# A change to a kernel

A Trainium2 kernel in Tile. Each change is traced through the code before it is run; then its result is given, and at the end why.

## The inputs

From the reference program:

~~~python
D_MODEL = 1024
BATCH = 1
SEQ = 1024
DEPTH = 2
N_MIXERS = 2
EXPAND = 2
E = EXPAND * D_MODEL
A_HEADS = 4
A_DH = E // A_HEADS
A_CONV = 4
QKV_BLOCK = 4
CHUNK = 64
B_CONV = 3
PLE_DIM = 256
N_A = (DEPTH + 1) // 2
N_B = DEPTH // 2
ALPHA = (2.0 * DEPTH) ** 0.25
BETA = (8.0 * DEPTH) ** -0.25
LN_EPS = 1e-5
GN_EPS = 1e-6
kernel_name = "hybrid_mlstm_shortconv_deepnorm"
_drawn_inputs = setup_inputs
def setup_inputs(seed: int = 0) -> dict:
    key = jax.random.key(seed)
    ks = jax.random.split(key, 24)
    nrm = jax.random.normal
    f32 = jnp.float32
    return {
        "x": nrm(ks[0], (BATCH, SEQ, D_MODEL), f32),
        "p": nrm(ks[1], (DEPTH, BATCH, SEQ, PLE_DIM), f32),
        "a_w_in": nrm(ks[2], (N_A, D_MODEL, 3 * E + 2 * A_HEADS), f32) * D_MODEL ** -0.5,
        "a_conv_w": nrm(ks[3], (N_A, A_CONV, E), f32) * A_CONV ** -0.5,
        "a_conv_b": 0.01 * nrm(ks[4], (N_A, E), f32),
        "a_w_q": nrm(ks[5], (N_A, E // QKV_BLOCK, QKV_BLOCK, QKV_BLOCK), f32) * QKV_BLOCK ** -0.5,
        "a_w_k": nrm(ks[6], (N_A, E // QKV_BLOCK, QKV_BLOCK, QKV_BLOCK), f32) * QKV_BLOCK ** -0.5,
        "a_w_v": nrm(ks[7], (N_A, E // QKV_BLOCK, QKV_BLOCK, QKV_BLOCK), f32) * QKV_BLOCK ** -0.5,
        "a_b_i": 0.1 * nrm(ks[8], (N_A, A_HEADS), f32),
        "a_b_f": jnp.linspace(3.0, 6.0, A_HEADS, dtype=f32)[None, :] + 0.1 * nrm(ks[9], (N_A, A_HEADS), f32),
        "a_gn_w": 1.0 + 0.02 * nrm(ks[10], (N_A, E), f32),
        "a_skip": 1.0 + 0.02 * nrm(ks[11], (N_A, E), f32),
        "a_w_out": nrm(ks[12], (N_A, E, D_MODEL), f32) * (E ** -0.5) * BETA,
        "b_w_in": nrm(ks[13], (N_B, D_MODEL, 4 * E), f32) * D_MODEL ** -0.5,
        "b_conv_w": nrm(ks[14], (N_B, B_CONV, E), f32) * B_CONV ** -0.5,
        "b_w_out": nrm(ks[15], (N_B, E, D_MODEL), f32) * (E ** -0.5) * BETA,
        "ln_g": 1.0 + 0.02 * nrm(ks[16], (DEPTH, D_MODEL), f32),
        "ln_b": 0.02 * nrm(ks[17], (DEPTH, D_MODEL), f32),
        "ple_w": nrm(ks[18], (DEPTH, PLE_DIM, D_MODEL), f32) * PLE_DIM ** -0.5,
        "ple_gate_w": nrm(ks[19], (DEPTH, D_MODEL, D_MODEL), f32) * D_MODEL ** -0.5,
    }
def setup_inputs(seed=0):
    import zlib
    import numpy as np
    out = dict(_drawn_inputs(seed))
    spreads = {}
    factors = {'a_conv_b': 8.0, 'a_b_i': 64.0, 'a_gn_w': 47.093, 'a_skip': 43.168}
    for name, (base, spread) in spreads.items():
        noise = np.random.default_rng([zlib.crc32(name.encode()), seed]).standard_normal(out[name].shape)
        drawn = base * np.exp(spread * noise) if base else spread * noise
        out[name] = __import__('jax').numpy.asarray(drawn.astype(out[name].dtype))
    for name, factor in factors.items():
        out[name] = (out[name] * factor).astype(out[name].dtype)
    return out
~~~

## The kernel

This version passes the check below.

~~~python
import math
from contextlib import ExitStack
import concourse.bass as bass
import concourse.tile as tile
from concourse import mybir
from concourse._compat import with_exitstack
F32 = mybir.dt.float32
F32R = mybir.dt.float32r
AF = mybir.ActivationFunctionType
ALU = mybir.AluOpType
P = 128
HALF = 512
SEQ = 1024
DM = 1024
E = 2048
HEADS = 4
CTH = 4
ALPHA = 4.0 ** 0.25
LN_EPS = 1e-5
GN_EPS = 1e-6
FAR = 1.0e30
SLOTS = 98
WARM = 10
GATE_WAITS = (1, 2, 3)
EARLY = "XXOXXO"
PACE = 2.2
AHEAD = {"load": 6, "split": 4}
ATTN = {"load": 4, "split": 2}
@with_exitstack
def trunk(ctx: ExitStack, tc: tile.TileContext, I, out: bass.AP):
    nc = tc.nc
    cp = ctx.enter_context(tc.tile_pool(name="const", bufs=1))
    sl = ctx.enter_context(tc.tile_pool(name="slots", bufs=SLOTS))
    sm = ctx.enter_context(tc.tile_pool(name="small", bufs=4))
    ps = ctx.enter_context(tc.tile_pool(name="psum", bufs=8, space=bass.MemoryType.PSUM))
    dr = ctx.enter_context(tc.tile_pool(name="scratch", bufs=1, space=bass.MemoryType.DRAM))
    count = [0]
    part = ["a"]
    def slot(dt=F32):
        count[0] += 1
        return sl.tile([P, HALF], dt, tag="s", name=f"{part[0]}_{count[0]}")
    def bank(dt=F32):
        count[0] += 1
        return ps.tile([P, HALF], dt, tag="p", name=f"P{part[0]}_{count[0]}")
    def small(shape, tag):
        count[0] += 1
        return sm.tile(shape, F32, tag=tag, name=f"{tag}{count[0]}")
    def const(shape, name):
        return cp.tile(shape, F32, name=name)
    mm = nc.tensor.matmul
    def split(src, hi_on, lo_on):
        hi, lo = slot(F32R), slot(F32R)
        if hi_on == "act":
            nc.scalar.copy(hi, src)
        else:
            nc.vector.tensor_copy(hi, src)
        (nc.vector if lo_on == "dve" else nc.gpsimd).tensor_tensor(
            out=lo, in0=src, in1=hi.bitcast(F32), op=ALU.subtract)
        return hi, lo
    def cols(j, n=P):
        return slice(j * n, (j + 1) * n)
    def three(acc, lhs, rhs, first, last):
        (lh, ll), (rh, rl) = lhs, rhs
        mm(acc, lh, rh, start=first, stop=False)
        mm(acc, lh, rl, start=False, stop=False)
        mm(acc, ll, rh, start=False, stop=last)
    xcdram = dr.tile([16, 2, P, HALF], F32, name="xcdram")
    ydram = dr.tile([16, 2, P, HALF], F32, name="ydram")
    mdram = dr.tile([32, P], F32, name="mdram")
    x2dram = dr.tile([8, 2, P, HALF], F32, name="x2dram")
    stream = []
    WA, WB = I["wa"], I["wb"]
    for h in range(HEADS):
        nx, no = 0, 0
        for what in EARLY + "O" * (CTH - EARLY.count("O")):
            if what == "X":
                stream += [("wx", WA[CTH * h + nx, j]) for j in range(2)]
                nx += 1
            else:
                for n in (1, 2):
                    stream += [("wa", WA[16 * n + CTH * h + no, j]) for j in range(2)]
                no += 1
    for h in range(2):
        for c in range(2):
            for k in range(16):
                if c == 0:
                    stream.append(("ya", ydram[k, h]))
                stream.append(("woa", I["woa"][cols(k), cols(c, HALF)]))
    for h in range(2):
        for c in range(8):
            stream += [("wga", I["wga"][c, j]) for j in range(2)]
    for c in range(16):
        for n in (1, 2, 3, 0):
            stream += [("wb", WB[16 * n + c, j]) for j in range(2)]
    for h in range(2):
        for c in range(2):
            for k in range(16):
                stream.append(("wob", I["wob"][cols(k), cols(c, HALF)]))
    for h in range(2):
        for c in range(8):
            stream += [("wgb", I["wgb"][c, j]) for j in range(2)]
    raws, splits = {}, {}
    pos = {"raw": 0, "split": 0, "take": 0}
    ahead = {"load": 4, "split": 2}
    def fetch_one(i):
        if i not in raws:
            raws[i] = slot()
            nc.sync.dma_start(raws[i], stream[i][1])
    def split_one(i):
        fetch_one(i)
        if i not in splits:
            splits[i] = split(raws[i], "act", "dve")
            raws[i] = None
    def prepare(n):
        while pos["split"] < min(pos["take"] + n, len(stream)):
            split_one(pos["split"])
            pos["split"] += 1
    def take(kind):
        i = pos["take"]
        assert stream[i][0] == kind, (stream[i][0], kind)
        prepare(1 + ahead["split"])
        pos["take"] += 1
        while pos["raw"] < min(i + 1 + ahead["load"], len(stream)):
            fetch_one(pos["raw"])
            pos["raw"] += 1
        got = splits[i]
        splits[i] = None
        return got
    def take2(kind):
        return [take(kind), take(kind)]
    def step(gen, n=1):
        return all([next(gen, "end") != "end" for _ in range(n)])
    def drain(gen):
        for _ in gen:
            pass
    xsplit = [[None] * 2 for _ in range(8)]
    def load_x(k, h):
        raw = slot()
        nc.sync.dma_start(raw, I["xt"][cols(k), cols(h, HALF)])
        xsplit[k][h] = split(raw, "act", "dve")
    part[0] = "start"
    warm = cp.tile([P, HALF], mybir.dt.bfloat16, name="warm")
    nc.vector.memset(warm, 0.0)
    acc = bank()
    for n in range(WARM):
        mm(acc, warm[:, :P], warm, start=(n == 0), stop=(n == WARM - 1))
    split_one(0)
    load_x(0, 0)
    split_one(2)
    for k in (1, 2, 3):
        load_x(k, 0)
    split_one(1)
    load_x(4, 0)
    split_one(3)
    for k in (5, 6, 7):
        load_x(k, 0)
    pos["split"] = 4
    cpack = const([P, sum(n for _, n in PACK)], "cpack")
    gpack = slot()[:, :320]
    where = {}
    for key, n in PACK:
        o = sum(m for _, m in PACK[:len(where)])
        where[key] = cpack[:, o:o + n]
    ident, mask = where["ident"], where["mask"]
    convw = where["convw"].rearrange("p (a b) -> p a b", b=4)
    wv = where["wv"].rearrange("p (a b c) -> p a b c", b=4, c=4)
    bconvw = where["bconvw"].rearrange("p (a b) -> p a b", b=3)
    convb, gnw, skip = (where[k] for k in ("convb", "gnw", "skip"))
    lng, lnb = (where[k].rearrange("p (a b) -> p a b", b=8) for k in ("lng", "lnb"))
    triu = gpack[:, 0:128]
    wk, wq = (gpack[:, 128 + 64 * n:192 + 64 * n].rearrange("p (a b c) -> p a b c", b=4, c=4) for n in range(2))
    wgt = gpack[:, 256:320].rearrange("p (k g) -> p k g", g=8)
    for k in range(8):
        load_x(k, 1)
        if k == 3:
            nc.sync.dma_start(cpack, I["cpack"])
            nc.sync.dma_start(gpack, I["gpack"])
    ones = const([P, P], "ones")
    nc.gpsimd.memset(ones, 1.0)
    mhalf = const([P, 4], "mhalf")
    nc.gpsimd.memset(mhalf, -0.5)
    identr = cp.tile([P, P], F32R, name="identr")
    mean = cp.tile([P, P], F32R, name="mean")
    onesr = cp.tile([P, P], F32R, name="onesr")
    qk = const([P, 4, 4, 4], "qk")
    wghl = cp.tile([P, 8, 16], F32R, name="wghl")
    def prepare_constants():
        nc.vector.tensor_copy(identr, ident)
        nc.vector.tensor_copy(onesr, ones)
        nc.vector.tensor_scalar(out=mean, in0=ones, scalar1=1.0 / DM, scalar2=None, op0=ALU.mult)
        prod = slot()[:, :256].rearrange("p (h a b c) -> p h a b c", h=4, b=4, c=4)
        for hd in range(HEADS):
            nc.vector.tensor_tensor(out=prod[:, hd], in0=wq[:, hd].unsqueeze(2).to_broadcast([P, 4, 4, 4]),
                                    in1=wk[:, hd].unsqueeze(1).to_broadcast([P, 4, 4, 4]), op=ALU.mult)
            nc.vector.tensor_reduce(out=qk[:, hd], in_=prod[:, hd], axis=mybir.AxisListType.X, op=ALU.add)
        nc.vector.tensor_scalar(out=qk, in0=qk, scalar1=512.0 ** -0.5, scalar2=None, op0=ALU.mult)
        nc.vector.tensor_copy(wghl[:, :, 0:8], wgt)
        nc.vector.tensor_tensor(out=wghl[:, :, 8:16], in0=wgt, in1=wghl[:, :, 0:8].bitcast(F32), op=ALU.subtract)
    def in_groups(ws, rhs, h, mid=None):
        accs = [bank() for _ in ws]
        for k in range(8):
            if k == 4 and mid is not None:
                mid()
            for acc, w in zip(accs, ws):
                hi, lo = w[k // 4]
                three(acc, (hi[:, cols(k % 4)], lo[:, cols(k % 4)]), rhs[k][h], k == 0, k == 7)
        return accs
    def in_group(w, rhs, h, mid=None):
        return in_groups([w], rhs, h, mid)[0]
    def transposed(parts):
        got = []
        for n in range(2):
            tp = bank(F32R)
            for j in range(4):
                nc.tensor.transpose(tp[:, cols(j)], parts[j][n], identr)
            got.append(tp.bitcast(F32))
        return got
    G = {}
    def gates():
        grow = [slot()[:16, :], slot()[:16, :]]
        for h in range(2):
            acc = bank()[:16, :]
            for k in range(8):
                for n in range(2):
                    mm(acc, wghl[:, k, :], xsplit[k][h][n], start=(k == 0 and n == 0), stop=(k == 7 and n == 1))
            nc.scalar.activation(grow[h], acc, AF.Identity, bias=where["bif"][:16, 0:1])
        yield
        gp = bank()
        for t in range(8):
            nc.tensor.transpose(gp[:, t * 16:(t + 1) * 16], grow[t // 4][:, cols(t % 4)], ident[:16, :16])
        gpv = gp[:, :128].rearrange("p (t g) -> p t g", g=16)
        gt = const([P, 8, 8], "gt")
        nc.vector.tensor_copy(gt, gpv[:, :, 0:8])
        nc.vector.tensor_tensor(out=gt, in0=gt, in1=gpv[:, :, 8:16], op=ALU.add)
        gi, gf = gt[:, :, 0:4], gt[:, :, 4:8]
        shp = [P, 8, 4]
        nabs, e1, u, lf = (const(shp, n) for n in ("nabs", "e1", "u1", "lf"))
        nc.vector.scalar_tensor_tensor(out=nabs, in0=gf, scalar=-1.0, in1=gf, op0=ALU.mult, op1=ALU.min)
        nc.scalar.activation(e1, nabs, AF.Exp)
        nc.vector.tensor_scalar(out=u, in0=e1, scalar1=1.0, scalar2=None, op0=ALU.add)
        ln = const(shp, "ln")
        nc.scalar.activation(ln, u, AF.Ln)
        du = const(shp, "du")
        nc.vector.scalar_tensor_tensor(out=du, in0=u, scalar=-1.0, in1=e1, op0=ALU.add, op1=ALU.subtract)
        nc.vector.reciprocal(u, u)
        nc.vector.tensor_tensor(out=du, in0=du, in1=u, op=ALU.mult)
        nc.vector.tensor_tensor(out=ln, in0=ln, in1=du, op=ALU.subtract)
        nc.vector.scalar_tensor_tensor(out=lf, in0=gf, scalar=0.0, in1=ln, op0=ALU.min, op1=ALU.subtract)
        yield
        ap_ = bank()
        lf2 = lf.rearrange("p t h -> p (t h)")
        mm(ap_[:, 0:32], triu, lf2, start=True, stop=True)
        mm(ap_[:, 32:64], ones, lf2, start=True, stop=True)
        at = const([P, 2, 8, 4], "at")
        nc.vector.tensor_copy(at.rearrange("p a t h -> p (a t h)"), ap_[:, :64])
        aloc, tot = at[:, 0], at[:, 1]
        b = const(shp, "bs")
        nc.vector.tensor_tensor(out=b, in0=gi, in1=aloc, op=ALU.subtract)
        yield
        bp = bank()
        nc.tensor.transpose(bp[:32, :P], b.rearrange("p t h -> p (t h)"), ident)
        br = slot()[:32, :P]
        nc.vector.tensor_copy(br, bp[:32, :P])
        cm = slot()[:32, :P]
        nc.vector.tensor_tensor_scan(out=cm, data0=br, data1=br, initial=-3.0e38, op0=ALU.max, op1=ALU.max)
        yield
        clp = bank()
        mm(clp[:, :32], cm[:, P - 1:P].to_broadcast([32, P]), ident[:32, :32], start=True, stop=True)
        cl = const([P, 8, 4], "cl")
        nc.vector.tensor_copy(cl.rearrange("p t h -> p (t h)"), clp[:, :32])
        mst = const([P, 8, 4], "mst")
        nc.vector.memset(mst[:, 0, :], 0.0)
        for h in range(HEADS):
            nc.vector.tensor_tensor_scan(out=mst[:, 1:8, h], data0=cl[:, 0:7, h], data1=tot[:, 0:7, h],
                                         initial=0.0, op0=ALU.max, op1=ALU.add)
        ws = const(shp, "ws")
        nc.vector.tensor_tensor(out=ws, in0=b, in1=tot, op=ALU.add)
        et = const([P, 8, 8, 4], "et")
        for j in range(1, 8):
            if j >= 2:
                nc.vector.tensor_tensor(out=et[:, j, 0:j - 1, :], in0=et[:, j - 1, 0:j - 1, :],
                                        in1=tot[:, j - 1:j, :].to_broadcast([P, j - 1, 4]), op=ALU.add)
            nc.vector.tensor_copy(et[:, j, j - 1, :], ws[:, j - 1, :])
        yield
        msp = bank()
        mm(msp[:32, :1], mst[0:1].rearrange("p t h -> p (t h)"), ones[0:1, 0:1], start=True, stop=True)
        msc = const([32, 1], "msc")
        nc.vector.tensor_copy(msc, msp[:32, :1])
        mrow = slot()[:32, :P]
        nc.vector.tensor_scalar(out=mrow, in0=cm, scalar1=msc[:, 0:1], scalar2=None, op0=ALU.max)
        nc.sync.dma_start(mdram, mrow)
        yield
        mtp = bank()
        nc.tensor.transpose(mtp[:, :32], mrow, ident[:32, :32])
        mj = const(shp, "mj")
        nc.vector.tensor_tensor(out=mj.rearrange("p t h -> p (t h)"), in0=mtp[:, :32],
                                in1=aloc.rearrange("p t h -> p (t h)"), op=ALU.add)
        expnm = const(shp, "expnm")
        nc.scalar.activation(expnm, mj, AF.Exp, scale=-1.0)
        G.update(b=b, et=et, expnm=expnm)
    def taps(dst, src, before, weights, n):
        for d in range(1, n):
            tap = weights[:, n - 1 - d:n - d]
            nc.vector.scalar_tensor_tensor(out=dst[:, d:], in0=src[:, :HALF - d], scalar=tap,
                                           in1=dst[:, d:], op0=ALU.mult, op1=ALU.add)
            if before is not None:
                nc.vector.scalar_tensor_tensor(out=dst[:, :d], in0=before[:, HALF - d:], scalar=tap,
                                               in1=dst[:, :d], op0=ALU.mult, op1=ALU.add)
    for hd in range(HEADS):
        part[0] = "xm"
        xm = [[None] * 2 for _ in range(CTH)]
        xc = [[None] * 2 for _ in range(CTH)]
        vt = [[None] * 4 for _ in range(2)]
        qt = [[None] * 4 for _ in range(2)]
        def mix(dst, c, src, w):
            for o in range(4):
                if c == 0:
                    dst[o] = slot()
                    nc.scalar.activation(dst[o], src, AF.Copy, scale=w[:, c, o:o + 1])
                else:
                    nc.vector.scalar_tensor_tensor(out=dst[o], in0=src, scalar=w[:, c, o:o + 1], in1=dst[o],
                                                   op0=ALU.mult, op1=ALU.add)
        def conv(c, h, acc):
            ct = CTH * hd + c
            m = slot()
            nc.scalar.copy(m, acc)
            xm[c][h] = m
            cv = slot()
            nc.scalar.activation(cv, acc, AF.Identity, bias=convb[:, ct:ct + 1], scale=convw[:, ct, 3:4])
            yield 0
            taps(cv, m, xm[c][0] if h else None, convw[:, ct, :], 4)
            yield 2.2
            sg = slot()
            nc.scalar.activation(sg, cv, AF.Sigmoid)
            mix(vt[h], c, m, wv[:, hd])
            if h:
                xm[c] = None
            m = None
            yield 2.65 if c else 0
            nc.vector.tensor_tensor(out=sg, in0=cv, in1=sg, op=ALU.mult)
            nc.sync.dma_start(xcdram[ct, h], sg)
            cv = None
            yield 0.6
            hi, lo = slot(F32R), slot(F32R)
            nc.scalar.copy(hi, sg)
            mix(qt[h], c, sg, qk[:, hd])
            yield 2.65 if c else 0
            nc.gpsimd.tensor_tensor(out=lo, in0=sg, in1=hi.bitcast(F32), op=ALU.subtract)
            xc[c][h] = hi, lo
        work = []
        credit = [0.0]
        def advance():
            gen = work.pop(0)
            cost = next(gen, None)
            if cost is not None:
                work.insert(min(1, len(work)), gen)
            return cost or 0.0
        def tick():
            credit[0] = min(credit[0], 0.0) + PACE
            while work and credit[0] > 0:
                credit[0] -= advance()
        def start_conv(c, h, acc):
            cv = conv(c, h, acc)
            next(cv)
            work.append(cv)
        side = gates() if hd == 0 else iter(())
        place = [0]
        def between():
            if place[0] not in GATE_WAITS:
                step(side)
            place[0] += 1
            tick()
        ahead.update(AHEAD)
        v = []
        def finish_values(h):
            parts = []
            for o in range(4):
                parts.append(split(vt[h][o], "act", "dve"))
                vt[h][o] = None
                if o % 2:
                    yield 1.2
            for j in range(4):
                th, tl = transposed([(hi[:, cols(j)], lo[:, cols(j)]) for hi, lo in parts])
                hi, lo = slot(F32R), slot(F32R)
                nc.scalar.copy(hi, th)
                nc.scalar.copy(lo, tl)
                v.append((hi, lo))
                yield 1.2
        def queries(h):
            q = []
            for o in range(4):
                q.append(split(qt[h][o], "act", "dve"))
                qt[h][o] = None
                if o % 2:
                    yield 1.2
            state[h] = q, maxima(h), slot()
        def maxima(h):
            m = slot()
            src = mdram.rearrange("(t h) p -> h t p", h=HEADS)[hd, 4 * h:4 * h + 4, :]
            nc.sync.dma_start(m.rearrange("p (t c) -> p t c", c=P), src.unsqueeze(0).to_broadcast([P, 4, P]))
            return m
        def decay(h, s, m):
            d = slot()
            for j in range(max(s - 4 * h, 0), 4):
                jb = 4 * h + j
                if jb == s:
                    nc.vector.scalar_tensor_tensor(out=d[:, cols(j)], in0=m[:, cols(j)],
                                                   scalar=G["b"][:, s, hd:hd + 1], in1=mask,
                                                   op0=ALU.subtract, op1=ALU.add)
                    nc.scalar.activation(d[:, cols(j)], d[:, cols(j)], AF.Exp, scale=-1.0)
                else:
                    nc.scalar.activation(d[:, cols(j)], m[:, cols(j)], AF.Exp, scale=-1.0,
                                         bias=G["et"][:, jb, s, hd:hd + 1])
            return d
        def scores(h, s, q):
            lo = P * max(s - 4 * h, 0)
            acc = bank()
            for c in range(CTH):
                xh, xl = xc[c][s // 4]
                three(acc[:, lo:], (xh[:, cols(s % 4)], xl[:, cols(s % 4)]),
                      (q[c][0][:, lo:], q[c][1][:, lo:]), c == 0, c == CTH - 1)
            return acc
        def weigh(h, s, sc, d, pacc):
            lo = P * max(s - 4 * h, 0)
            nc.vector.tensor_tensor(out=d[:, lo:], in0=sc[:, lo:], in1=d[:, lo:], op=ALU.mult)
            ph, pl = slot(F32R), slot(F32R)
            nc.scalar.copy(ph[:, lo:], d[:, lo:])
            nc.vector.tensor_tensor(out=pl[:, lo:], in0=d[:, lo:], in1=ph[:, lo:].bitcast(F32), op=ALU.subtract)
            if s == 0:
                nc.gpsimd.tensor_copy(pacc, d)
            else:
                nc.gpsimd.tensor_tensor(out=pacc[:, lo:], in0=pacc[:, lo:], in1=d[:, lo:], op=ALU.add)
            return ph, pl
        hnt = [[None] * 4 for _ in range(2)]
        def norm(h, num, pacc):
            dn = bank()
            for j in range(4):
                mm(dn[:, cols(j, 4)], pacc[:, cols(j)], ones[:, :4], start=True, stop=True)
            mv = small([P, 4, 2], "mv")
            for j in range(4):
                st = small([P, 6], "st")
                nc.vector.bn_stats(st, num[j])
                nc.vector.bn_aggr(mv[:, j, :], st)
            dd = small([P, 4], "dd")
            nc.vector.tensor_copy(dd, dn[:, :16].rearrange("p (j c) -> p j c", c=4)[:, :, 0])
            r = small([P, 4], "r")
            nc.vector.scalar_tensor_tensor(out=r, in0=dd, scalar=-1.0, in1=dd, op0=ALU.mult, op1=ALU.max)
            nc.vector.tensor_tensor(out=r, in0=r, in1=G["expnm"][:, 4 * h:4 * h + 4, hd], op=ALU.max)
            nc.vector.reciprocal(r, r)
            t = small([P, 4], "t")
            nc.vector.tensor_tensor(out=t, in0=r, in1=r, op=ALU.mult)
            nc.vector.tensor_tensor(out=t, in0=t, in1=mv[:, :, 1], op=ALU.mult)
            nc.vector.tensor_scalar(out=t, in0=t, scalar1=GN_EPS, scalar2=None, op0=ALU.add)
            rs = small([P, 4], "rs")
            nc.gpsimd.tensor_tensor(out=rs, in0=t, in1=mhalf, op=ALU.pow)
            nc.vector.tensor_tensor(out=rs, in0=rs, in1=r, op=ALU.mult)
            nb = small([P, 4], "nb")
            nc.vector.scalar_tensor_tensor(out=nb, in0=mv[:, :, 0], scalar=-1.0, in1=rs, op0=ALU.mult, op1=ALU.mult)
            hns = []
            for j in range(4):
                hn = slot()
                nc.scalar.activation(hn, num[j], AF.Identity, bias=nb[:, j:j + 1], scale=rs[:, j:j + 1])
                hns.append(hn)
            yield
            hls = [split(hn, "act", "dve") for hn in hns]
            yield
            hns = None
            for c in range(CTH):
                th, tl = transposed([(hi[:, cols(c)], lo[:, cols(c)]) for hi, lo in hls])
                hnt[h][c] = slot()
                nc.scalar.copy(hnt[h][c], th)
                nc.vector.tensor_tensor(out=hnt[h][c], in0=tl, in1=hnt[h][c], op=ALU.add)
                yield
        items = [(0, s) for s in range(4)] + [(1, s) for s in range(8)]
        state = {}
        pend = []
        def lead():
            h, s = items[len(pend)]
            q, m, pacc = state[h]
            d = decay(h, s, m)
            sc = scores(h, s, q)
            pend.append(weigh(h, s, sc, d, pacc))
        def project_gates(c, mid):
            wo = take2("wa")
            wz = take2("wa")
            for h in range(2):
                so, sz = slot(), slot()
                acc = in_group(wo, xsplit, h, mid)
                nc.scalar.activation(so, acc, AF.Sigmoid)
                mid()
                acc = in_group(wz, xsplit, h, mid)
                nc.scalar.activation(sz, acc, AF.Sigmoid)
                nc.vector.tensor_tensor(out=sz, in0=acc, in1=sz, op=ALU.mult)
                held.append((c, h, so, sz))
                mid()
        def apply_gates(c, h, so, sz):
            ct = CTH * hd + c
            x = slot()
            nc.sync.dma_start(x, xcdram[ct, h])
            nc.vector.scalar_tensor_tensor(out=so, in0=hnt[h][c], scalar=gnw[:, ct:ct + 1], in1=so,
                                           op0=ALU.mult, op1=ALU.mult)
            nc.vector.scalar_tensor_tensor(out=so, in0=x, scalar=skip[:, ct:ct + 1], in1=so,
                                           op0=ALU.mult, op1=ALU.add)
            nc.vector.tensor_tensor(out=sz, in0=sz, in1=so, op=ALU.mult)
            nc.sync.dma_start(ydram[ct, h], sz)
        held = []
        nx, no = 0, 0
        if hd == 0:
            ws = [take2("wx"), take2("wx")]
            accs = in_groups(ws, xsplit, 0)
            start_conv(0, 0, accs[0])
            start_conv(1, 0, accs[1])
            prepare_constants()
            tick()
            accs = in_groups(ws, xsplit, 1, tick)
            tick()
            start_conv(0, 1, accs[0])
            start_conv(1, 1, accs[1])
            tick()
            step(side)
            tick()
            nx = 2
        for what in EARLY[nx:]:
            if what == "X":
                part[0] = "xm"
                w = take2("wx")
                for h in range(2):
                    acc = in_group(w, xsplit, h, between)
                    between()
                    start_conv(nx, h, acc)
                nx += 1
                if nx == CTH:
                    work += [finish_values(0), queries(0)]
                    last = finish_values(1)
            else:
                part[0] = "oz"
                project_gates(no, between)
                no += 1
        while work:
            advance()
        drain(side)
        ahead.update(ATTN)
        part[0] = "at"
        work += [last, queries(1)]
        lead()
        lead()
        num = None
        side = iter(())
        for i, (h, s) in enumerate(items):
            tick()
            if i == 3:
                while work:
                    advance()
            if i not in (2, 3) and len(pend) < len(items):
                lead()
            if s == 0:
                num = [bank() for _ in range(4)]
            ph, pl = pend[i]
            pend[i] = None
            for j in range(max(s - 4 * h, 0), 4):
                three(num[j], (ph[:, cols(j)], pl[:, cols(j)]), v[s], s == 0, s == 4 * h + j)
            if i >= 4:
                step(side)
            if i >= 9:
                prepare(i - 6)
            if s == 4 * h + 3:
                drain(side)
                side = norm(h, num, state[h][2])
                step(side)
                if h == 0:
                    lead()
                    lead()
        part[0] = "oz"
        if hd == HEADS - 1:
            ahead.update(load=16, split=3)
        def settle():
            if not step(side) and held:
                apply_gates(*held.pop(0))
        for c in range(no, CTH):
            project_gates(c, settle)
        drain(side)
        for item in held:
            apply_gates(*item)
    def summed(total, x):
        if not total:
            total.append(x)
        elif len(total) == 1:
            total.append(slot())
            nc.gpsimd.tensor_tensor(out=total[1], in0=total[0], in1=x, op=ALU.add)
        else:
            nc.gpsimd.tensor_tensor(out=total[1], in0=total[1], in1=x, op=ALU.add)
    def project(h, ysp, wkind, residual, r, total):
        ysplit = [None] * 16
        for c in range(2):
            res = []
            acc = [bank() for _ in range(4)]
            for k in range(16):
                if c == 0:
                    ysplit[k] = ysp(k)
                wh, wl = take(wkind)
                if k == 8:
                    for t in range(4):
                        x = slot()
                        nc.sync.dma_start(x, residual(4 * c + t, h))
                        res.append(x)
                for t in range(4):
                    three(acc[t], (wh[:, cols(t)], wl[:, cols(t)]), ysplit[k], k == 0, k == 15)
                if c == 1:
                    ysplit[k] = None
                yield
            for t in range(4):
                nc.vector.scalar_tensor_tensor(out=res[t], in0=res[t], scalar=ALPHA, in1=acc[t],
                                               op0=ALU.mult, op1=ALU.add)
                r.append(res[t])
                summed(total, res[t])
    def summed_rows(stationary, x):
        parts = split(x, "act", "dve")
        yield
        acc = bank()
        for n in range(2):
            mm(acc, stationary, parts[n], start=(n == 0), stop=(n == 1))
        return acc
    def layer_norm(layer, h, r, total, x, xs):
        mu = yield from summed_rows(mean, total[1])
        squares = []
        for k in range(8):
            nc.vector.tensor_tensor(out=r[k], in0=r[k], in1=mu, op=ALU.subtract)
            sq = slot()
            nc.scalar.activation(sq, r[k], AF.Square)
            summed(squares, sq)
            if k % 2:
                yield
        for _ in range(3):
            yield
        var = bank()
        for j in range(4):
            mm(var[:, cols(j, 4)], squares[1][:, cols(j)], ones[:, :4], start=True, stop=True)
        rt = small([P, 4], "rt")
        nc.vector.tensor_scalar(out=rt, in0=var[:, :16].rearrange("p (j c) -> p j c", c=4)[:, :, 0],
                                scalar1=1.0 / DM, scalar2=LN_EPS, op0=ALU.mult, op1=ALU.add)
        nc.gpsimd.tensor_tensor(out=rt, in0=rt, in1=mhalf, op=ALU.pow)
        diag = slot()
        nc.vector.tensor_tensor(out=diag.rearrange("p (j c) -> p j c", c=P),
                                in0=ident.unsqueeze(1).to_broadcast([P, 4, P]),
                                in1=rt.unsqueeze(2).to_broadcast([P, 4, P]), op=ALU.mult)
        for _ in range(2):
            yield
        rs = yield from summed_rows(onesr, diag)
        yield
        for k in range(8):
            nc.vector.tensor_tensor(out=r[k], in0=r[k], in1=rs, op=ALU.mult)
            nc.scalar.activation(r[k], r[k], AF.Identity, bias=lnb[:, layer, k:k + 1], scale=lng[:, layer, k:k + 1])
            x[k][h] = r[k]
            xs[k][h] = split(r[k], "act", "dve")
            r[k] = None
            yield
    def ple_operands(layer, pw, pt, deeper):
        todo = [(pw, I["plew"][layer, cols(k), cols(c, HALF)]) for k in range(2) for c in range(2)]
        todo += [(pt[0], I["pt"][layer, cols(k), cols(0, HALF)]) for k in range(2)]
        for n, (dst, src) in enumerate(todo):
            raw = slot()
            nc.sync.dma_start(raw, src)
            yield
            dst.append(split(raw, "act", "dve"))
            ahead["split"] += deeper
            ahead["load"] += deeper
    def second_pt(layer, pt):
        for k in range(2):
            raw = slot()
            nc.sync.dma_start(raw, I["pt"][layer, cols(k), cols(1, HALF)])
            yield
            pt[1].append(split(raw, "act", "dve"))
            yield
    def grid(n, m):
        return [[None] * m for _ in range(n)]
    def both_halves(layer, ysp, wkind, residual, late, early):
        x, xs = grid(8, 2), grid(8, 2)
        rs, totals = [[], []], [[], []]
        for n, _ in enumerate(project(0, ysp(0), wkind, residual, rs[0], totals[0])):
            if n == 29:
                early()
        side = layer_norm(layer, 0, rs[0], totals[0], x, xs)
        for n, _ in enumerate(project(1, ysp(1), wkind, residual, rs[1], totals[1])):
            if n % 2:
                step(side)
            if n >= 20:
                step(late)
        drain(side)
        drain(late)
        return x, xs, layer_norm(layer, 1, rs[1], totals[1], x, xs)
    def gated(layer, wkind, x, xs, pw, pt, side, emit):
        more = second_pt(layer, pt)
        for h in range(2):
            for c in range(8):
                w = take2(wkind)
                acc = in_group(w, xs, h, lambda: step(side))
                step(side)
                step(more)
                pp = bank()
                for k in range(2):
                    wh, wl = pw[2 * k + c // 4]
                    three(pp, (wh[:, cols(c % 4)], wl[:, cols(c % 4)]), pt[h][k], k == 0, k == 1)
                step(side)
                sg = slot()
                nc.scalar.activation(sg, acc, AF.Sigmoid)
                nc.vector.tensor_tensor(out=sg, in0=pp, in1=sg, op=ALU.mult)
                nc.vector.tensor_tensor(out=sg, in0=sg, in1=x[c][h], op=ALU.add)
                emit(c, h, sg)
            drain(side)
    part[0] = "outa"
    ahead.update(load=16, split=4)
    pw, pt = [], ([], [])
    x1, x1s, side = both_halves(0, lambda h: lambda k: take("ya"), "woa",
                                lambda k, h: I["xt"][cols(k), cols(h, HALF)],
                                ple_operands(0, pw, pt, 0), lambda: None)
    ahead.update(load=4, split=2)
    part[0] = "ga"
    x2s = grid(8, 2)
    def keep(c, h, x2):
        nc.sync.dma_start(x2dram[c, h], x2)
        x2s[c][h] = split(x2, "act", "dve")
    gated(0, "wga", x1, x1s, pw, pt, side, keep)
    part[0] = "b"
    yb = grid(16, 2)
    for c in range(16):
        w = take2("wb")
        cg = []
        for h in range(2):
            acc = in_group(w, x2s, h)
            g = slot()
            nc.scalar.copy(g, acc)
            cg.append(g)
        w = take2("wb")
        cv = []
        for h in range(2):
            acc = in_group(w, x2s, h)
            nc.vector.tensor_tensor(out=cg[h], in0=acc, in1=cg[h], op=ALU.mult)
            u = slot()
            nc.vector.tensor_scalar(out=u, in0=cg[h], scalar1=bconvw[:, c, 2:3], scalar2=None, op0=ALU.mult)
            taps(u, cg[h], cg[0] if h else None, bconvw[:, c, :], 3)
            cv.append(u)
        w = take2("wb")
        for h in range(2):
            acc = in_group(w, x2s, h)
            sz = slot()
            nc.scalar.activation(sz, acc, AF.Sigmoid)
            nc.vector.tensor_tensor(out=sz, in0=acc, in1=sz, op=ALU.mult)
            nc.vector.tensor_tensor(out=cv[h], in0=cv[h], in1=sz, op=ALU.mult)
        w = take2("wb")
        for h in range(2):
            acc = in_group(w, x2s, h)
            nc.vector.tensor_tensor(out=cv[h], in0=acc, in1=cv[h], op=ALU.mult)
            yb[c][h] = cv[h]
    part[0] = "outb"
    ybs = []
    def split_yb(n):
        while len(ybs) < min(n, 32):
            h, k = divmod(len(ybs), 16)
            ybs.append(split(yb[k][h], "act", "dve"))
            yb[k][h] = None
    def take_yb(h):
        def get(k):
            i = 16 * h + k
            split_yb(i + 1 if k == 15 else i + 2)
            got = ybs[i]
            ybs[i] = None
            return got
        return get
    ahead.update(load=6, split=3)
    pw, pt = [], ([], [])
    x3, x3s, side = both_halves(1, take_yb, "wob", lambda k, h: x2dram[k, h],
                                ple_operands(1, pw, pt, 1), lambda: split_yb(18))
    part[0] = "gb"
    gated(1, "wgb", x3, x3s, pw, pt, side,
          lambda c, h, x: nc.sync.dma_start(out[cols(c), cols(h, HALF)], x))
PACK = [("ident", 128), ("mask", 128), ("convw", 64), ("convb", 16), ("gnw", 16), ("skip", 16),
        ("wv", 64), ("bconvw", 48), ("lng", 16), ("lnb", 16), ("bif", 1)]
def _layout(inputs):
    import numpy as np
    a = {k: np.asarray(v) for k, v in inputs.items()}
    c = np.ascontiguousarray
    def stationary(w):
        k, n = w.shape
        t = w.reshape(2, 4, P, n // P, P)
        return c(t.transpose(3, 0, 2, 1, 4).reshape(n // P, 2, P, HALF))
    def per_channel(v):
        return c(v.reshape(v.shape[0] // P, P).T)
    win = a["a_w_in"][0]
    f = np.float32
    idx = np.arange(P)
    def flat(v):
        return v.reshape(P, -1)
    def channels_first(v, n):
        return flat(v.reshape(n, 16, P).transpose(2, 1, 0))
    def mixes(v):
        return flat(v.reshape(HEADS, P, 4, 4).transpose(1, 0, 2, 3))
    order = np.arange(E).reshape(HEADS, P, CTH).transpose(0, 2, 1).reshape(-1)
    bif = np.zeros((P, 1), f)
    bif[0:4, 0] = a["a_b_i"][0]
    bif[4:8, 0] = a["a_b_f"][0]
    small = {
        "ident": np.eye(P, dtype=f),
        "mask": np.where(idx[:, None] <= idx[None, :], f(0), f(FAR)).astype(f),
        "convw": channels_first(a["a_conv_w"][0][:, order], 4),
        "convb": per_channel(a["a_conv_b"][0][order]),
        "gnw": per_channel(a["a_gn_w"][0][order]),
        "skip": per_channel(a["a_skip"][0][order]),
        "wv": mixes(a["a_w_v"][0]),
        "bconvw": channels_first(a["b_conv_w"][0], 3),
        "lng": per_channel(a["ln_g"].reshape(-1)),
        "lnb": per_channel(a["ln_b"].reshape(-1)),
        "bif": bif,
    }
    triu = (idx[:, None] <= idx[None, :]).astype(f)
    wgt = flat(win[:, 3 * E:].reshape(8, P, 8).transpose(1, 0, 2))
    return {
        "xt": c(a["x"][0].T),
        "pt": c(a["p"][:, 0].transpose(0, 2, 1)),
        "wa": stationary(win[:, :3 * E].reshape(DM, 3, E)[:, :, order].reshape(DM, 3 * E)),
        "cpack": c(np.concatenate([small[k] for k, _ in PACK], axis=1)),
        "gpack": c(np.concatenate([triu, mixes(a["a_w_k"][0]), mixes(a["a_w_q"][0]), wgt], axis=1)),
        "woa": c(a["a_w_out"][0][order]),
        "wga": stationary(a["ple_gate_w"][0]),
        "wb": stationary(a["b_w_in"][0]),
        "wob": c(a["b_w_out"][0]),
        "wgb": stationary(a["ple_gate_w"][1]),
        "plew": c(a["ple_w"]),
    }
def build(arrays):
    import concourse.bacc as bacc
    nc = bacc.Bacc("TRN2", target_bir_lowering=False, num_devices=1)
    I = {k: nc.dram_tensor(k, v.shape, mybir.dt.from_np(v.dtype), kind="ExternalInput").ap()
         for k, v in arrays.items()}
    out = nc.dram_tensor("out", (DM, SEQ), F32, kind="ExternalOutput").ap()
    with tile.TileContext(nc) as tc:
        trunk(tc, I, out)
    return nc
def kernel(**inputs):
    from concourse.bass_utils import run_bass_kernel_spmd
    arrays = _layout(inputs)
    nc = build(arrays)
    r = run_bass_kernel_spmd(nc, [arrays], core_ids=[0])
    return r.results[0]["out"].T.reshape(1, SEQ, DM)
~~~

## The check

Each version is built for the chip and then run in the instruction-level simulator with its race detector on. The run must end, and the outputs must be finite and agree with the reference within bounds. A version can fail by a data race, a semaphore race, a deadlock, NaN or inf, wrong values, a read of memory that it has not written, or a refusal by the build. The simulator fills memory that was never written with NaN and refuses most reads of bytes that still belong to an earlier tile. Tile gives a tile its slot at its first write; tiles of one tag take their slots in the order in which the code first writes them, while other ready work may be reordered; a deadlock over slots is found when the kernel is built.

## Change 1, to the kernel above

~~~diff
--- before.py
+++ after.py
@@ -22,7 +22,7 @@
 SLOTS = 98
 WARM = 10
 GATE_WAITS = (1, 2, 3)
-EARLY = "XXOXXO"
+EARLY = "XXOXXOO"
 PACE = 2.2
 AHEAD = {"load": 6, "split": 4}
 ATTN = {"load": 4, "split": 2}
~~~

### Trace

1. The diff has one hunk: `EARLY` goes from "XXOXXO" to "XXOXXOO". It alters the host-side `stream` order, the number of `project_gates` calls before attention, and how long the `so`/`sz` slots in `held` stay alive. The tag touched is "s" (98 slots); PSUM tag "p" is used by the same calls at other times. No shape or DRAM tensor changes.

2. Stream order. `for what in EARLY + "O" * (CTH - EARLY.count("O"))`: before, "XXOXXO" + "OO"; after, "XXOXXOO" + "O". Both give X X O X X O O O. The stream is therefore identical, with `WA[16 * n + CTH * h + no, j]` for no = 0..3. Does a `take` assertion break? For hd 0, `ws` takes four "wx", nx=2, `EARLY[2:]` = "OXXOO": wa×4, wx×4, wa×4, wa×4, and after attention `range(3, 4)` takes four more "wa". The kinds match, and closing count 16 "wa" agrees per head.

3. Indices in held. `held.append((c, h, so, sz))` with c = 0, 1, 2 early gives 6 entries (12 slots) held through attention instead of 4 entries (8 slots). `apply_gates` pops each later: `settle` during c=3, then the `for item in held` loop. While `side` is live, `settle` only steps norm; afterwards it pops. project_gates calls mid per h: in_group 1, mid 1, in_group 1, mid 1 = 4, so 8 per c. Before, c=2,3 gave 16 calls; now 8. Norm has 1+1+4 yields, first one stepped already, so about 5 further steps plus an end step; 2 pops follow, and the rest go in the final loop. `drain(side)` precedes that loop, so every `hnt[1][c]` is written. Since `held` is FIFO and `hnt` is read only after norm finishes, values hold.

4. The pop in the final loop: is an item applied twice? `held.pop(0)` removes it, and the loop runs over what is left. Closed.

5. `between` and the conv queue. `place` runs further: 8 more ticks. After the last X, `work` holds convs, finish_values(0), queries(0). The extra O drains more through `tick` before `while work: advance()`. An empty `work` makes tick only set the credit to at most 0 + 2.2. `side` gates steps past its end return "end" harmlessly. `last = finish_values(1)` is set at nx == CTH. Closed.

6. Slot pressure is the live matter: 98 slots of 2 KiB, allocated at first write in code order. Live slots at attention in head 0:
- xsplit 8×2×2 = 32;
- xc 4×2×2 = 16;
- v for h=0: 4×2 = 8, and later 16;
- q(0): 8;
- qt[1]: 4, vt[1]: 4;
- m and pacc: 2;
- held: 12 instead of 8;
- gpack: its last reader is early in gates/prepare_constants, so it is released.
That sums to 86 with held 12. Stream lookahead: ATTN {"load": 4, "split": 2}, but AHEAD {"load": 6, "split": 4} left 4 splits (8 slots) and 2 raws beyond the last take: 10. Total 96.

7. Two `lead()` calls follow: each needs d, ph, pl, with d released after weigh; pend entries hold 2 each. Two pends = 4, so 96+4 = 100, plus d. That exceeds 98. Can slots free? Before `lead`, `work += [last, queries(1)]` only queues them.

8. The baseline at the same point: 82+10+4 = 96, plus d = 97 at the peak of the second lead (ph, pl while d is live). That fits 98 by one. So the baseline was tuned near the limit; four more is 101.

9. Does the demand form a cycle? The second `lead` first-writes d, ph, pl. After 96: first d = 97, first ph = 98, first pl = 99: no slot. Held slots wait for `apply_gates` (after attention); xsplit waits for later heads; xc, q for later scores; vt[1], qt[1] for `last`/`queries(1)`, coded after; stream splits for later takes. pl's release sources all sit later in code, and later "s" tiles are written after pl.

10. Could the count be overstated? Is the lookahead truly 4 splits? At the last take, `prepare(5)` runs with pos["take"] = i, splitting to i+5, so after the take 4 remain; raws reach i+7, leaving 2. The `sz` mults release nothing held. vt[0] is freed by finish_values(0), qt[0] by queries(0); xm is cleared for h=1. Confirmed at 96 before `lead`.

11. Forecast: slot exhaustion at the first leads in head 0, with pl waiting for readers behind it. It is met when the build allocates slots, on every schedule, since all 98 holders are read by later code. Nothing else was found wrong.

Verdict before the run: it deadlocks (chance of passing: 6 in 100).

### Result

The version deadlocked.

~~~text
DeadlockException: Deadlock detected!
Tile at_305_1486 (needed by I-1488, InstTensorCopy from kernel.py::385) is waiting for a slot of tag 's' of pool 'slots' (bufs=98); all of that tag's slots are held by at_269_1357, at_270_1358, at_271_1361, at_272_1362, at_273_1365, at_274_1366, at_275_1369, at_276_1370, at_285_1412, at_286_1413, at_287_1416, at_288_1417, at_289_1420, at_290_1421, at_291_1424, at_292_1425, at_299_1469, at_300_1470, at_301_1473, oz_120_492, oz_121_493, oz_131_600, oz_132_601, oz_137_611, oz_138_612, oz_139_618, oz_140_619, oz_191_924, oz_192_925, oz_194_955, oz_195_956, oz_198_1004, oz_199_1005, oz_201_1019, oz [cut]
Tile Pat_311_1510 (needed by I-1511, InstMatmult from kernel.py::215) is waiting for a slot of tag 'p' of pool 'psum' (bufs=8); all of that tag's slots are held by Pat_281_1396, Pat_282_1397, Pat_283_1398, Pat_284_1399, Pat_303_1476, Pat_304_1481, Pat_307_1496, Pat_308_1501.
If the tiles on a line above must be live at the same time, raise bufs= for their tag or give some of them another tag.
  line 841, in kernel: nc = build(arrays)
  line 835, in build: with tile.TileContext(nc) as tc:
~~~

## Trying a fix

The first line of the message stops at `at_305`: the first slot of `v[5]`, written in `finish_values(1)` at i == 2, later than the leads that steps 7 to 11 blame. The cut list leaves a likely count: `at` 19 (eight `vt[1]` split parts, eight `qt[1]` parts, two for `v[4]`, one `maxima`), `xsplit` 32, `xc` 16, `v[0..3]` 8, first `pacc` 1, `held` 12, stream 10: 98. The third `O` in `EARLY` added four to `held`. On the bank line, `num` holds 281 to 284; 303/304 await the `v[5]` copies and 307/308 the copies after them, so `Pat_311`, whose transposes would free the `vt[1]` parts, never comes. A repair must supply two slots before attention. Raising `SLOTS` presses SBUF; `AHEAD` is prefetch depth only.

~~~diff
--- before.py
+++ after.py
@@ -25,5 +25,5 @@
 EARLY = "XXOXXOO"
 PACE = 2.2
-AHEAD = {"load": 6, "split": 4}
+AHEAD = {"load": 3, "split": 1}
 ATTN = {"load": 4, "split": 2}
 @with_exitstack
~~~

One split pair and two raws remain after the last early take, 4 slots instead of 10, so the blocked point has six spare and needs two. From i == 9 `prepare` deepens the stream again, but only after the last scores release `xc` and the queries. The new risk is the third early projection in later heads, where its weights overlap `finish_values(0)`; their matmuls need banks only, so they can free slots. The order of takes is unchanged. Chance of passing: 87 in 100.

The patched version passed the check.

The pass confirms that `AHEAD` at 3 and 1 lets the build finish and the outputs agree; the patched version was not run on a chip. It cures the fault and keeps the third early "O", giving up prefetch depth before attention. "A repair must supply two slots" is too weak, since `norm`'s four `hn` slots and the lead coded after them need more than two, and "needs two" is too strict: one free slot at this point would get past it. With it `at_305` is written, its copy drains `Pat_303`, `Pat_311` takes that bank, and its transposes free the four high parts of `vt[1]`. One free bank would do the same. The low parts need the next bank, so `Pat_311` does not free all the `vt[1]` parts, as the try has it. Lowering `ahead` only before the last early `project_gates` is another place.

## Why change 1 failed

The check's text decides it: a tile takes its slot at its first write, in code order within its tag, so no later first write of tag "s" may pass a waiting one. The four `num` banks stay held too: `norm` reads them out into slots coded after `at_305`, and its own bank `dn` is coded after `Pat_311`. Before the change `held` kept 8 slots, and by the same count 94 were taken here. The second value pair then fit, its source banks drained, and j=3's transposes could run and free the value splits.

On a chip. The build stops while the instructions are being ordered, so no program exists and nothing reaches a chip.

The trace in hindsight. Right outcome, wrong stall point. Step 6 decided it: `held` 12 and lookahead 10 are correct. Step 9's "first pl = 99: no slot" is false: the leads got through. "pl's release sources all sit later in code" does not block, because ready value matmuls freed `pend` pairs and scores freed q(0). Step 9 also starts the second lead from 96, dropping the first lead's pair. Step 10's "Confirmed at 96 before `lead`" is 95, and so is step 6's "Total 96": `pacc` gets its slot only in the first `weigh`. Step 11's "at the first leads" falls with step 9, and its "since all 98 holders are read by later code" proves no deadlock, because ready later code may run first and free them. So do step 7's 100 and step 8's 101, which keep both leads' pairs live at once. Step 1's "alters the host-side `stream` order" is false, as step 2 shows: the stream is identical. Step 3's "2 pops follow" is 3: 8 calls, 5 yields left. The PSUM half of the cycle was not examined. The result confirms the slot shortage, and the patched version, which changes only the prefetch depth, agrees with it.

To carry over. When a change makes tiles of a nearly full tag live longer, count that tag at every later point that needs new slots before it frees old ones, and check whether another full tag, such as that of the PSUM banks, blocks the work that would free them.
